# A change to a kernel

A Trainium2 kernel in raw Bass. Each change is traced through the code before it is run; then its result is given, and at the end why.

## The inputs

From the reference program:

~~~python
D_MODEL = 1024
BATCH = 1
SEQ = 512
DEPTH = 1
HEAD_DIM = 64
ATTN_SCALE = HEAD_DIM ** -0.5
SWA_Q_HEADS = 8
SWA_KV_HEADS = 2
SWA_GROUP = SWA_Q_HEADS // SWA_KV_HEADS
SWA_WINDOW = 128
SWA_BLOCK = 128
MOBA_HEADS = 8
MOBA_BLOCK = 256
MOBA_TOPK = 3
MOBA_Q_CHUNK = 32
NUM_BUCKETS = 32
MAX_EXACT = NUM_BUCKETS // 2
MAX_DISTANCE = 2048
N_ATTN_HEADS = SWA_Q_HEADS + MOBA_HEADS
SWA_Q_W = SWA_Q_HEADS * HEAD_DIM
SWA_KV_W = SWA_KV_HEADS * HEAD_DIM
MOBA_W = MOBA_HEADS * HEAD_DIM
N_BRANCHES = 2
IN_WIDTHS = (SWA_Q_W, SWA_KV_W, SWA_KV_W, MOBA_W, MOBA_W, MOBA_W, D_MODEL, D_MODEL)
IN_TOTAL = SWA_Q_W + 2 * SWA_KV_W + 3 * MOBA_W + N_BRANCHES * D_MODEL
D_FF = 4 * D_MODEL
N_MOD = 6
RMS_EPS = 1e-6
DEPTH_2 = 2
N_EVEN = (DEPTH_2 + 1) // 2
N_ODD = DEPTH_2 // 2
MIX_W = D_MODEL
A_WIDTH = MIX_W // 2
A_GROUPS = 8
A_GDIM = A_WIDTH // A_GROUPS
CHUNK = 128
B_WIDTH = MIX_W // 2
B_HEADS = 8
B_HDIM = B_WIDTH // B_HEADS
QBLOCK = 128
C_HEADS = 4
C_V = MIX_W // C_HEADS
def setup_inputs(seed=0):
    out = dict(first_inputs(seed))
    for name, value in second_inputs(seed + 1).items():
        if name != "x":
            out[name + "_2"] = value
    return out
def setup_inputs(seed=0):
    import zlib
    import numpy as np
    out = dict(_drawn_inputs(seed))
    spreads = {}
    factors = {'norm1_g': 7.591,
     'norm2_g': 2.879,
     'attn_sinks': 64.0,
     'sg_ln_g_2': 4.029,
     'sg_ln_b_2': 8.0,
     'sb_q_norm_g_2': 6.675,
     'sb_k_norm_g_2': 6.704,
     'od_conv_b_2': 8.0,
     'od_i_b_2': 64.0,
     'od_out_norm_g_2': 3.662}
    for name, (base, spread) in spreads.items():
        noise = np.random.default_rng([zlib.crc32(name.encode()), seed]).standard_normal(out[name].shape)
        drawn = base * np.exp(spread * noise) if base else spread * noise
        out[name] = jnp.asarray(drawn.astype(out[name].dtype))
    for name, factor in factors.items():
        out[name] = (out[name] * factor).astype(out[name].dtype)
    return out
~~~

## The kernel

This version passes the check below. Parts that the changes do not touch are left out, as marked.

~~~python
import itertools
from contextlib import ExitStack
import numpy as np
import concourse.bass as bass
from concourse import mybir
P = 128
S = 512
KT = 8
F32 = mybir.dt.float32
F32R = mybir.dt.float32r
ALU = mybir.AluOpType
ACT = mybir.ActivationFunctionType
AX = mybir.AxisListType.X
NEG = -1.0e30
EPS = 1e-6
NRAW = 4
NHL = 3
ARENA_N = 16800
COLS = {}
_at = 0
for _name, _n in (("ada_b", 48), ("norm1", 8), ("norm2", 8), ("final", 8), ("mix0", 8), ("mix1", 8),
                  ("mlp0", 8), ("mlp1", 8), ("sinks", 8), ("qn", 1), ("kn", 1), ("convw", 32), ("convb", 8),
                  ("ong", 8), ("ib", 1), ("fb", 1)):
    COLS[_name] = (_at, _at + _n)
    _at += _n
NPAR = _at
CC = {"ident": (0, 128), "ones": (128, 256), "bd": (256, 384), "U": (384, 512), "tri": (512, 640),
# ... lines 28 to 43 stand in the diff
            out += [(tag + "i", 8 * b + n) for n in range(8)] + [(tag + "o", 8 * b + n) for n in range(8)]
        return out
    plan += mlp("m0")
    plan += [("eq", 0), ("ek", 0)] + [("evg", c) for c in range(4)] + [("ev", c) for c in range(4)]
    plan += [(t, n) for n in (1, 2, 3) for t in ("eq", "ek")]
    plan += [("eu", n) for n in range(4)]
    plan += [("ewo", n) for n in range(8)]
    plan += mlp("m1")
    plan += [("og8", 0)] + [("oqk", n) for n in (0, 4, 1, 5, 2, 6, 3, 7)] + [("ov", c) for c in range(8)]
    plan += [("oo", n) for n in range(8)]
    plan += [("owo", n) for n in range(8)]
    plan += mlp("m2")
    return plan
PLAN = chunk_plan()
AT = {key: i for i, key in enumerate(PLAN)}
SPLITS = [key for key in PLAN if key[0] != "ada"]
NO = {key: n for n, key in enumerate(SPLITS)}
ADAS = [key for key in PLAN if key[0] == "ada"]
# ... lines 62 to 72 stand in the diff
PIECES = [(0, 512), (512, 1024), (1024, 1280)]
NORM = (0, 1, 2, 4, 5, 6)
RS = (0, 2, 4, 12, 14, 16)
BRING = {0: 1, 2: 2, 3: 3, 4: 4, 5: 5}
MLP = {"m0": 0, "m1": 32, "m2": 64}
RES = {"wo": 0, "ewo": 8, "owo": 16}
FOLD = {"m0": 0, "ewo": 8, "m1": 16, "owo": 24}
class Sems(dict):
    def __init__(self, make):
        self.make = make
# ... lines 83 to 92 stand in the diff
        def sb(name, shape, dt=F32):
            return ctx.enter_context(nc.sbuf_tensor(name, shape, dt))
        sem = Sems(lambda name: ctx.enter_context(nc.semaphore(name)))
        A, B = [[sb(f"R{b}{p}", [P, KT, S], F32R) for p in "hl"] for b in range(2)]
        WH = sb("WH", [P, NHL, 1024], F32R)
        WL = sb("WL", [P, NHL, 1024], F32R)
        RAW = sb("RAW", [P, NRAW, 1024])
        XT = sb("XT", [P, KT, S])
# ... lines 101 to 104 left out
        TMP = sb("TMP", [P, 4, S])
# ... lines 106 to 109 left out
        PSB = [ctx.enter_context(nc.psum_tensor(f"ps{i}", [P, S], F32)) for i in range(8)]
        def ps(b, lo=0, hi=S):
            return PSB[b][:, lo:hi]
        def pc(name, j=0):
            return par[:, COLS[name][0] + j:COLS[name][0] + j + 1]
# ... lines 115 to 118 left out
        def blocks(ap, n):
            return ap.rearrange("p (a b) -> p a b", a=n)
# ... lines 121 to 124 left out
        class Arena:
            def __init__(self):
                self.at = 0
            def take(self, *shape):
                n = 1
                for d in shape:
                    n *= d
                v = ARENA[:, self.at:self.at + n]
                self.at += n
                assert self.at <= ARENA_N, self.at
                if len(shape) == 2:
                    v = v.rearrange("p (a b) -> p a b", b=shape[1])
                return v
        ones1, ident = cc("ones")[:, 0:1], cc("ident")
        xs, xn = (ARENA[:, o:o + 4096].rearrange("p (a b) -> p a b", b=S) for o in (2560, 9216))
        nrs = NS[:, 7, 0:4]
        ar = Arena()
# ... lines 142 to 148 stand in the diff
        ar = Arena()
        QE, KE, VE, MX, VG = ar.take(4, S), ar.take(4, S), ar.take(4, S), ar.take(4, S), ar.take(4, S)
        LG, LB = CSB[:, 0:512], CSB[:, 512:1024]
        SQ2 = CSB[:, 0:512]
        SW, SBT, st, HN = ar.take(8, 128), ar.take(4, 128), ar.take(4, 16), ar.take(64)
        Z01, SP0, TS = ar.take(2, 1280), ar.take(1280), ar.take(384)
# ... lines 155 to 157 left out
        ar = Arena()
# ... lines 159 to 164 left out
        ar.at = at0
# ... lines 166 to 168 left out
        def rev(q, n):
            v = TR[:, q, 0:n]
            return bass.AP(v.tensor, v.offset + n - 1, [v.ap[0], [-1, n]])
        def mod_col(j):
            return mod[:, j:j + 1]
        def sync(e):
# ... lines 175 to 177 left out
            for i in range(len(PLAN)):
                r = i % NRAW
                if i >= NRAW:
                    before = PLAN[i - NRAW]
                    if before[0] == "ada":
                        e.wait_ge(sem["ada"], ADA_NO[before] + 1)
# ... lines 184 to 186 left out
            for k in range(KT):
                e.wait_ge(sem["mlp_x"], MLP["m2"] + 25 + k)
                e.dma_start(OUT[:, S * k:S * k + S], XT[:, k, :]).then_inc(sem["d_out"], 16)
            e.wait_ge(sem["d_out"], 16 * KT)
        free = {}
        def tensor(e):
            def open_bank(b):
                for name, v in free.pop(b, ()):
                    e.wait_ge(sem[name], v)
# ... lines 196 to 199 left out
            def gemm(jobs, x, ready=None, mid=None, mid_at=5):
                for k in range(KT):
                    if k == mid_at and mid is not None:
                        mid()
                    for key, b, after in jobs:
                        n = NO[key]
                        s = n % NHL
                        if k == 0:
                            e.wait_ge(sem["w_lo"], n + 1)
                            open_bank(b)
                        if ready is not None:
                            e.wait_ge(sem[ready(k)[0]], ready(k)[1])
                        w = slice(128 * k, 128 * k + 128)
                        t = three(b, WH[:, s, w], WL[:, s, w], x[0][:, k, :], x[1][:, k, :], k == 0, k == KT - 1)
                        if k == KT - 1:
                            t.then_inc(sem["mm"])
                for key, b, after in jobs:
                    free[b] = (after,)
# ... lines 218 to 265 left out
            def first_projections():
# ... lines 267 to 270 left out
                for n, (lo, hi) in enumerate(((0, 512), (512, 640))):
                    e.matmul(PSB[2 + n][0:16, 0:hi - lo], rbt[0:32, :], oh[0:32, lo:hi],
                             start=True, stop=True).then_inc(sem["vb_ps"])
                    free[2 + n] = (("vb_sb", n + 1),)
                gemm([(("ka", 0), 0, ("qkv", 5))], A)
                gemm([(("va", 0), 1, ("qkv", 6))], A)
                for c in range(4):
                    vgemm_part("vb", 0, c, A, (2, 3, 4, 5), ("tok", 0))
                e.wait_ge(sem["qkv"], 6)
                for tt in range(4):
# ... lines 281 to 391 stand in the diff
                for n in range(8):
                    i = NO["br", n]
                    s = i % NHL
                    e.wait_ge(sem["w_lo"], i + 1)
                    for half in range(2):
                        b = WIDE[(2 * n + half) % 4]
                        open_bank(b)
                        for k in range(4 * half, 4 * half + 4):
                            if n == 0:
                                e.wait_ge(sem["o_lo"], k + 1)
                            w = slice(128 * k, 128 * k + 128)
                            t = three(b, WH[:, s, w], WL[:, s, w], B[0][:, k, :], B[1][:, k, :], k % 4 == 0, k % 4 == 3)
                        t.then_inc(sem["mm" if half else "br_a"])
# ... lines 405 to 457 left out
            def head_apply(c):
                e.wait_ge(sem["hn"], 3 * c + 3)
                for m, b in ((2 * c, 3), (2 * c + 1, 7)):
                    open_bank(b)
                    for tt in range(4):
                        for r0 in (0, 64):
                            at = 8 * m + 2 * tt + r0 // 64
# ... lines 465 to 468 left out
            def spatial():
                e.wait_ge(sem["sw"], 1)
                for gp in range(4):
                    b = WIDE[(2 + gp) % 4]
                    open_bank(b)
                    for tt in range(4):
                        e.wait_ge(sem["ln2"], 4 * tt + 4)
                        for g in (2 * gp, 2 * gp + 1):
                            r0 = 64 * (g % 2)
# ... lines 478 to 481 left out
            def st_a(h):
                c, r0 = h // 2, 64 * (h % 2)
                e.wait_ge(sem["qkn"], 2 * c + 2)
                parts = [[(i, 128 * i, 128 * i + 128, 128 * i) for i in range(4)],
# ... lines 486 to 511 left out
            def st_c(h):
                r0 = 64 * (h % 2)
# ... lines 514 to 566 left out
            def ml_a(h):
                e.wait_ge(sem["silu"], 2 * h + 2)
                for i in range(4):
                    b, c0 = (2, 3, 6, 6)[i], (0, 0, 64, 320)[i]
# ... lines 571 to 609 left out
            def odd():
# ... lines 611 to 627 left out
                for h, b in enumerate((2, 3, 7, 6)):
                    open_bank(b)
                    at = CC["sel"][0] + 128 * h
# ... lines 631 to 663 left out
        def scalar(e):
            his = iter(range(len(SPLITS)))
            def hi(times=1):
                for n in itertools.islice(his, times):
                    i = AT[SPLITS[n]]
                    e.wait_ge(sem[f"raw{i % NRAW}"], 16 * (i // NRAW + 1))
                    if n >= NHL:
                        e.wait_ge(sem["mm"], n - NHL + 1)
                    e.activation(WH[:, n % NHL, :], RAW[:, i % NRAW, :], ACT.Copy).then_inc(sem["w_hi"])
# ... lines 673 to 679 left out
            def bring(i):
                e.wait_ge(sem["spr"], NORM[i] + 1)
                e.activation(SQ[:], ps(7), ACT.Copy).then_inc(sem["rb"])
            def square(i, k, x_done):
                e.wait_ge(sem[x_done[0]], x_done[1])
                if k == 0:
                    e.activation(SQ[:], XT[:, 0, :], ACT.Square).then_inc(sem["sq"])
# ... lines 687 to 689 left out
                e.activation(TMP[:, k % 4, :], XT[:, k, :], ACT.Square).then_inc(sem["sq"])
            def fold(k, g, x_done):
                e.wait_ge(sem[x_done[0]], x_done[1])
                e.activation(B[0][:, k, :], XT[:, k, :], ACT.Identity, scale=g).then_inc(sem["fhi"])
            def start():
                e.dma_start(CSB[:], bass.AP(CV.tensor, CV.offset, [[0, P], [1, 1024]])).then_inc(sem["d_c"], 16)
# ... lines 696 to 699 left out
                for k in range(KT):
                    e.wait_ge(sem[f"d_x{k - k % 2}"], 16)
                    e.activation(xs[:, k, :], XT[:, k, :], ACT.Square).then_inc(sem["sq"])
# ... lines 703 to 705 left out
                for k in range(KT):
# ... lines 707 to 713 left out
                    e.activation(A[0][:, k, :], TMP[:, k % 4, :], ACT.Copy).then_inc(sem["h1_hi"])
                hi(3)
            def keep(key, dst, b, done):
                e.wait_ge(sem["mm"], NO[key] + 1)
                e.activation(dst, ps(b), ACT.Copy).then_inc(sem[done])
            def first_projections():
# ... lines 720 to 724 left out
                keep(("va", 0), TMP[:, 0, :], 1, "qkv")
                hi(4)
                for tt in range(4):
                    if tt < 3:
                        e.wait_ge(sem["vmm"], tt + 1)
                    else:
                        e.wait_ge(sem["mm"], NO["vb", 3] + 1)
# ... lines 732 to 752 stand in the diff
            def gate_b(n, weights=False):
                keep_b = n % 2 if n < 2 else WIDE[n % 4]
                e.wait_ge(sem["mm"], NO["gb", n] + 1)
                e.activation(GB[:, n, :], ps(keep_b), ACT.Sigmoid).then_inc(sem["gb"])
                if weights:
# ... lines 758 to 789 stand in the diff
            def merge():
                for n in range(8):
                    hi()
                    e.wait_ge(sem["mrg"], 3 * n + 3)
                    e.activation(A[0][:, n, :], TMP[:, 2 * n % 4, :], ACT.Copy).then_inc(sem["br_hi"])
                for k in range(8):
                    square(1, k, ("res_x", RES["wo"] + k + 1))
                    if k:
                        hi(2 if k == 1 else 1)
            def norm2():
                sqrt(NS[:, 1, 0:4], RS[1] + 1)
                for k in range(KT):
# ... lines 802 to 806 left out
                    else:
# ... lines 808 to 810 left out
                        e.activation(B[0][:, k, :], TMP[:, j, :], ACT.Copy).then_inc(sem["h2_hi"])
            def mlp(tag, norm, then=None):
                base = MLP[tag]
                for blk in range(4):
                    for n in range(8):
                        i = 8 * blk + n
                        j, b = i % 4, WIDE[(16 * blk + n) % 4]
                        if norm is None:
# ... lines 819 to 823 left out
                            e.activation(A[0][:, n, :], TMP[:, j, :], ACT.Copy).then_inc(sem["mlp_hi"])
                            if i:
                                hi(2 if i == 1 else 1)
                        else:
# ... lines 828 to 836 left out
                            e.activation(A[0][:, n, :], TMP[:, j, :], ACT.Copy).then_inc(sem["mlp_hi"])
# ... lines 838 to 1072 left out
        def vector(e):
            los, adas = iter(range(len(SPLITS))), iter(ADAS)
            def lo(times=1):
                for n in itertools.islice(los, times):
                    i, s = AT[SPLITS[n]], n % NHL
                    e.wait_ge(sem["w_hi"], n + 1)
                    e.tensor_tensor(WL[:, s, :], RAW[:, i % NRAW, :], r32(WH[:, s, :]),
                                    ALU.subtract).then_inc(sem["w_lo"])
            def ada():
                key = next(adas)
                i, j = AT[key], key[1]
                r, c0 = i % NRAW, COLS["ada_b"][0] + j
                e.wait_ge(sem[f"raw{r}"], 16 * (i // NRAW + 1))
                e.tensor_tensor_reduce(RAW[:, r, :], RAW[:, r, :], CSB[:], 1.0, par[:, c0:c0 + 1], ALU.mult, ALU.add,
                                       mod_col(j)).then_inc(sem["ada"])
            def scale_shift(k):
                ada()
                ada()
                e.wait_ge(sem["ada"], 2 * k + 2)
                e.scalar_tensor_tensor(gs[:, 8 + k:9 + k], mod_col(8 + k), 1.0, pc("norm1", k), ALU.add,
                                       ALU.mult).then_inc(sem["g1"])
            def mean_eps(i, n):
                e.wait_ge(sem["ss"], NORM[i] + 1)
                e.tensor_scalar(n, PSB[6][:, 0:4], 1.0 / 1024, EPS, ALU.mult, ALU.add).then_inc(sem["rs"])
            def rsqrt(i, n):
                e.wait_ge(sem["sqrt"], NORM[i] + 1)
                e.reciprocal(n, n).then_inc(sem["rs"])
# ... lines 1100 to 1102 left out
            def ssq(i, k):
                if k:
                    e.wait_ge(sem["sq"], 8 * i + k + 1)
                    e.wait_ge(sem["ssq"], 7 * i + k - 1)
                    e.tensor_tensor(SQ[:], SQ[:], TMP[:, k % 4, :], ALU.add).then_inc(sem["ssq"])
            def rest(dst, k, src, hi_done, done):
                e.wait_ge(sem[hi_done[0]], hi_done[1])
                e.tensor_tensor(dst[1][:, k, :], src, r32(dst[0][:, k, :]), ALU.subtract).then_inc(sem[done])
# ... lines 1111 to 1114 left out
            def add_x(k, b, done):
                e.tensor_tensor(XT[:, k, :], ps(b), XT[:, k, :], ALU.add).then_inc(sem[done])
            def add_gated(k, b, gate, done):
                e.scalar_tensor_tensor(XT[:, k, :], ps(b), gate, XT[:, k, :], ALU.mult, ALU.add).then_inc(sem[done])
            def start():
                for k in range(1, KT):
# ... lines 1121 to 1123 left out
                    e.tensor_tensor(xs[:, 0, :], xs[:, 0, :], xs[:, k, :], ALU.add).then_inc(sem["ssq"])
# ... lines 1125 to 1133 left out
                rest(A, 7, TMP[:, 3, :], ("h1_hi", 8), "h1_lo7")
                sk = COLS["sinks"][0]
                e.tensor_scalar(nsk, par[:, sk:sk + 8], -1.0, None, ALU.mult).then_inc(sem["nsk"])
                lo(4)
            def first_projections():
                e.wait_ge(sem["d_oh"], 48)
                for n, (c0, c1) in enumerate(((0, 512), (512, 640))):
                    e.wait_ge(sem["vb_ps"], n + 1)
# ... lines 1142 to 1216 stand in the diff
                    j, j2 = 2 * n % 4, (2 * n + 1) % 4
                    b, b2 = WIDE[2 * n % 4], WIDE[(2 * n + 1) % 4]
                    e.wait_ge(sem["br_a"], n + 1)
                    e.wait_ge(sem["ga_s"], n + 1)
                    e.tensor_tensor(TMP[:, j, :], ps(b), XT[:, n, :], ALU.mult).then_inc(sem["mrg"])
                    e.wait_ge(sem["mm"], NO["br", n] + 1)
                    e.wait_ge(sem["gb"], n + 1)
                    e.tensor_tensor(TMP[:, j2, :], ps(b2), GB[:, n, :], ALU.mult).then_inc(sem["mrg"])
                    e.wait_ge(sem["mrg"], 3 * n + 2)
                    e.tensor_tensor(TMP[:, j, :], TMP[:, j, :], TMP[:, j2, :], ALU.add).then_inc(sem["mrg"])
                    rest(A, n, TMP[:, j, :], ("br_hi", n + 1), "br_lo")
                for k in range(8):
                    e.wait_ge(sem["mm"], NO["wo", k] + 1)
# ... lines 1230 to 1234 left out
            def norm2():
                n2 = COLS["norm2"][0]
                e.wait_ge(sem["ada"], 48)
# ... lines 1238 to 1247 left out
                for k in range(0, KT, 2):
                    scaled(k)
                    e.wait_ge(sem["h2_hi"], k + 1)
                    e.scalar_tensor_tensor(B[1][:, k, :], TMP[:, k % 4, :], mod_col(24 + k), r32(B[0][:, k, :]),
                                           ALU.add, ALU.subtract).then_inc(sem["h2_lo"])
# ... lines 1253 to 1271 left out
                                e.wait_ge(sem["rb"], BRING[norm])
# ... lines 1273 to 1325 left out
            def head_norm(c):
                for m in (2 * c, 2 * c + 1):
                    mul, add = (1.0, 64 * EPS) if m % 2 == 0 else (1.0 / 64, EPS)
# ... lines 1329 to 1342 left out
            def st_z(h):
# ... lines 1344 to 1349 left out
                for p, b in ((1, 3), (2, 7)):
                    c0, c1 = PIECES[p]
# ... lines 1352 to 1356 left out
            def st_zd(h):
                Z = ZR[h % 3]
                for p, b in enumerate((2, 3, 7)):
                    c0, c1 = PIECES[p]
# ... lines 1361 to 1372 left out
                e.wait_ge(sem["rb"], BRING[2])
# ... lines 1374 to 1486 left out
            def ml_a(h):
# ... lines 1488 to 1491 left out
                for m, b in enumerate((2, 3, 6)):
                    c0, c1 = ((0, 512), (512, 896), (896, 1280))[m]
                    at = 64 if m == 2 else 0
# ... lines 1495 to 1546 left out
                e.wait_ge(sem["rb"], BRING[4])
# ... lines 1548 to 1600 left out
        def gpsimd(e):
            def x_norm(k):
                e.wait_ge(sem[f"d_x{k - k % 2}"], 16)
                e.tensor_tensor(xn[:, k, :], XT[:, k, :], SQ[:], ALU.mult).then_inc(sem["xn"])
            def low(k):
                e.wait_ge(sem["h1_hi"], k + 1)
                e.tensor_tensor(A[1][:, k, :], TMP[:, k % 4, :], r32(A[0][:, k, :]), ALU.subtract).then_inc(sem["h1_lo"])
            e.wait_ge(sem["rb"], BRING[0])
# ... lines 1609 to 1617 left out
            e.dma_start(oh[0:32, :], OH[0:32]).then_inc(sem["d_oh"], 16)
            e.dma_start(ohm[0:16, :], OH[32:48]).then_inc(sem["d_oh"], 16)
            e.dma_start(rbt[0:32, :], RB).then_inc(sem["d_oh"], 16)
# ... lines 1621 to 1631 stand in the diff
            for k in (1, 3, 5, 7):
                e.wait_ge(sem["h2_hi"], k + 1)
                e.tensor_tensor(B[1][:, k, :], TMP[:, k % 4, :], r32(B[0][:, k, :]),
# ... lines 1635 to 1641 left out
            for h in range(8):
# ... lines 1643 to 1646 left out
                e.tensor_tensor(TS[:, 256:384], L[:, 896:1024], L[:, 384:512], ALU.add).then_inc(sem["ts"])
                e.tensor_tensor(TS[:, 0:128], L[:, 1024:1152], L[:, 256:384], ALU.add).then_inc(sem["ts"])
                e.wait_ge(sem["ts"], 3 * h + 1)
                e.tensor_tensor(TS[:, 128:256], L[:, 1152:1280], TS[:, 256:384], ALU.add).then_inc(sem["ts"])
# ... lines 1651 to 1653 left out
            for h in range(4):
# ... lines 1655 to 1658 left out
                e.tensor_tensor(D, Wq[:, 128:512], Wq[:, 512:896], ALU.add).then_inc(done)
                e.wait_ge(done, 3 * h + 1)
                e.tensor_tensor(D[:, 128:384], D[:, 128:384], Wq[:, 896:1152], ALU.add).then_inc(done)
                e.wait_ge(done, 3 * h + 2)
                e.tensor_tensor(D[:, 256:384], D[:, 256:384], Wq[:, 1152:1280], ALU.add).then_inc(done)
# ... lines 1664 to 1693 left out
def kernel(**inputs):
# ... lines 1695 to 1701 left out
    win, ada = v["w_in"][0], v["ada_w"][0]
# ... lines 1703 to 1716 left out
    plan = chunk_plan()
# ... lines 1718 to 1721 left out
        elif k in cols:
            W[i] = std(cols[k][:, 128 * n:128 * n + 128])
        elif k in downs:
# ... lines 1725 to 1766 left out
~~~

## The check

Each version is built for the chip and then run in the instruction-level simulator with its race detector on. The run must end, and the outputs must be finite and agree with the reference within bounds. A version can fail by a data race, a semaphore race, a deadlock, NaN or inf, wrong values, a read of memory that it has not written, or a refusal by the build. The simulator fills memory that was never written with NaN and refuses most reads of bytes that still belong to an earlier tile.

## Change 1, to the kernel above

~~~diff
--- before.py
+++ after.py
@@ -28,16 +28,20 @@
       "cmask": (640, 768), "sel": (768, 1280), "smask": (1280, 1408), "pick": (1408, 1411)}
 NCON = 1412
 NCON0 = 256
+SIDE = [("qb", n) for n in range(4)] + [("kb", n) for n in range(4)] + [("ga", n) for n in range(8)]
 def chunk_plan():
     plan = [("ada", j + d) for j in range(8) for d in (8, 0)]
     plan[4:4] = [("qa", 0), ("qa", 1), ("qa", 2)]
     plan += [("qa", 3), ("ka", 0), ("va", 0)]
     plan += [("vb", c) for c in range(4)]
-    for n, f in enumerate([("qb", n) for n in range(4)] + [("kb", n) for n in range(4)]
-                          + [("ga", n) for n in range(8)]):
-        plan += [f, ("ada", 16 + 2 * n), ("ada", 17 + 2 * n)]
-    plan += [("gb", n) for n in range(8)]
-    plan += [("br", n) for n in range(8)] + [("wo", n) for n in range(8)]
+    late = iter([("ada", j) for j in range(16, 48)])
+    f = SIDE + [("gb", n) for n in range(8)] + [("br", n) for n in range(8)]
+    plan += f[:2]
+    for n in range(8):
+        plan += [next(late), f[2 * n + 2], next(late), f[2 * n + 3], next(late)]
+    for n in range(18, 26):
+        plan += [next(late), f[n]]
+    plan += f[26:] + [("wo", n) for n in range(8)]
     def mlp(tag):
         out = []
         for b in range(4):
@@ -62,11 +66,13 @@
 ADA_NO = {key: n for n, key in enumerate(ADAS)}
 WIDE = (0, 1, 4, 5)
 OQK = (0, 4, 1, 5, 2, 6, 3, 7)
-STEPS = [("s", h) for h in (0, 4, 1, 5, 2, 6, 3, 7)] + [("m", h) for h in range(8)]
-NS_ = len(STEPS)
-SIDE = [("qb", n) for n in range(4)] + [("kb", n) for n in range(4)] + [("ga", n) for n in range(8)]
+NP = 8
+SWA_TILES = [(e, i) for e in range(2) for i in range(4)]
+MOBA_TILES = [(e, i) for i in (3, 2, 0, 1) for e in range(2)]
 TODO = [(name, n) for n in range(4) for name in ("eq", "ek")]
 MOFF = [0, 128, 384, 768]
+SPT = [0, 128, 384, 640]
+MPT = [0, 512, 1024, 896]
 OFF = [0, 512, 896, 1152]
 WID = [512, 384, 256, 128]
 LATE = {0: (512, 384), 2: (896, 128), 1: (1024, 256)}
@@ -83,10 +89,19 @@
     def __missing__(self, name):
         self[name] = self.make(name)
         return self[name]
-def qk_count(n, i):
-    return 2 * n + (1 if i < 2 else 2) if n < 8 else 16 + 3 * (n - 8) + max(i, 1)
-def tr_count(n, part):
-    return 2 * n + part + 1 if n < 8 else 16 + 3 * (n - 8) + part + 1
+def heads(j):
+    return ("s", (j, j + 4)) if j < 4 else ("m", (2 * j - 8, 2 * j - 7))
+def tiles(j):
+    return SWA_TILES if j < 4 else MOBA_TILES
+def score_at(j, e, i):
+    if j < 4:
+        return 2 + 2 * e + i // 2, 256 * (i % 2), 128 if i == 0 else 256, 256 * i
+    b, c0 = {3: (2 + 2 * e, 0), 2: (3 + 2 * e, 0), 0: (3 + 2 * e, 384), 1: (7, 256 * e)}[i]
+    return b, c0, 128 * (i + 1), MOFF[i]
+def bank_done(j, b):
+    return 8 * j + max(m for m, (e, i) in enumerate(tiles(j)) if score_at(j, e, i)[0] == b) + 1
+def turned(j):
+    return 4 * j if j < 4 else 16 + 5 * (j - 4)
 def build(nc, W, X, CV, PAR, CON, OH, LNG, LNB, SGB, SGW, RB, OUT):
     scr = nc.dram_tensor("bias_scratch", (16, 640), F32)
     with ExitStack() as ctx:
@@ -142,7 +157,8 @@
         QA, KA, QB, KB = ar.take(4, S), ar.take(1, S), ar.take(4, S), ar.take(4, S)
         VA, VB = ar.take(4, 128), ar.take(4, S)
         TR, ER, PT = ar.take(2, S), ar.take(3, 1280), ar.take(2, 1280)
-        sm, nsk = ar.take(3, 32), ar.take(8)
+        sm, nsk = ar.take(4, 32), ar.take(8)
+        ERS = [ER[:, z, :] for z in range(3)] + [TMP[:].rearrange("p a b -> p (a b)")[:, 0:1280]]
         GB = Arena().take(8, S)
         oh, ohm, vbias = (ARENA[:, 13312 + 640 * n:13952 + 640 * n] for n in range(3))
         rbt = ARENA[:, 15232:15248]
@@ -281,111 +297,113 @@
                     t = e.transpose(ps(6, 128 * tt, 128 * tt + 128), TMP[:, 0, 128 * tt:128 * tt + 128], ident)
                 t.then_inc(sem["va_tr"])
                 free[6] = (("va", 1),)
-            def swa_a(n, h):
-                c, r0 = h % 4, 64 * (h // 4)
-                if n == 0:
+            def score(j, e_, i):
+                kind, c = heads(j)[0], j % 4
+                b, c0, w, _ = score_at(j, e_, i)
+                q, k = (QA[:, c, :], KA[:, 0, :]) if kind == "s" else (QB[:, c, :], KB[:, c, :])
+                k0 = max(0, 128 * (i - 1)) if kind == "s" else 0
+                r = slice(64 * e_, 64 * e_ + 64)
+                e.matmul(ps(b, c0, c0 + w), q[r, 128 * i:128 * i + 128], k[r, k0:k0 + w],
+                         start=True, stop=True).then_inc(sem["qk"])
+            def scores(j):
+                if j == 0:
                     e.wait_ge(sem["qkv"], 5)
-                for i in range(4):
-                    b = 2 + i // 2
-                    if i % 2 == 0:
+                if j >= 4:
+                    e.wait_ge(sem["side"], j + 1)
+                if j < 4:
+                    for i in range(4):
+                        if i % 2 == 0:
+                            open_bank(2 + i // 2)
+                            open_bank(4 + i // 2)
+                        score(j, 0, i)
+                        score(j, 1, i)
+                else:
+                    for b in (2, 4):
                         open_bank(b)
-                    k0 = max(0, 128 * (i - 1))
-                    w = 128 * (i + 1) - k0
-                    t = e.matmul(ps(b, 256 * (i % 2), 256 * (i % 2) + w), QA[r0:r0 + 64, c, 128 * i:128 * i + 128],
-                                 KA[r0:r0 + 64, 0, k0:k0 + w], start=True, stop=True)
-                    if i % 2:
-                        t.then_inc(sem["qk"])
-                        free[b] = (("smx", 4 * n + i + 1),)
-            def mb_a(n, h):
-                c, r0 = h // 2, 64 * (h % 2)
-                if h % 2 == 0:
-                    e.wait_ge(sem["side"], c + 5)
-                for i, (b, c0) in enumerate([(2, 0), (2, 128), (3, 0), (7, 0)]):
-                    if i != 1:
+                    score(j, 0, 3)
+                    score(j, 1, 3)
+                    for b in (3, 5):
                         open_bank(b)
-                    w = 128 * (i + 1)
-                    t = e.matmul(ps(b, c0, c0 + w), QB[r0:r0 + 64, c, 128 * i:128 * i + 128], KB[r0:r0 + 64, c, 0:w],
-                                 start=True, stop=True)
-                    if i:
-                        t.then_inc(sem["qk"])
-                        free[b] = (("smx", 4 * n + i + 1),)
-            def swa_b(n):
-                z = n % 3
-                e.wait_ge(sem["pn"], 4 * n + 4)
-                for half in range(2):
-                    b = 4 + half
+                    score(j, 0, 2)
+                    score(j, 1, 2)
+                    open_bank(7)
+                    score(j, 0, 1)
+                    score(j, 1, 0)
+                    score(j, 0, 0)
+                    score(j, 1, 1)
+                for b in (2, 3, 4, 5) if j < 4 else (2, 3, 4, 5, 7):
+                    free[b] = (("smx", bank_done(j, b)),)
+            def turn_swa(j):
+                for m, (e_, half) in enumerate((e_, half) for e_ in range(2) for half in range(2)):
+                    b, E = 2 + m, ERS[2 * (j % 2) + e_]
                     open_bank(b)
                     for i in (2 * half, 2 * half + 1):
                         for jj in range(1 if i == 0 else 2):
-                            c0 = 256 * (i % 2) + 128 * jj
-                            t = e.transpose(ps(b, c0, c0 + 128),
-                                            ER[:, z, 256 * i + 128 * jj:256 * i + 128 * jj + 128], ident)
+                            c0 = SPT[i] - (0 if half == 0 else SPT[2]) + 128 * jj
+                            t = e.transpose(ps(b, c0, c0 + 128), E[:, 256 * i + 128 * jj:256 * i + 128 * jj + 128],
+                                            ident)
                     t.then_inc(sem["tr"])
-                    free[b] = (("ptA", 2 * n + 2),) if half == 0 else (("ptD", n + 1),)
-            def turn(n, b, group, after):
-                z = n % 3
-                open_bank(b)
-                for m, (i, jb) in enumerate((i, jb) for jb in group for i in range(jb, 4)):
-                    t = e.transpose(ps(b, 128 * m, 128 * m + 128),
-                                    ER[:, z, MOFF[i] + 128 * jb:MOFF[i] + 128 * jb + 128], ident)
-                t.then_inc(sem["tr"])
-                free[b] = (after,)
-            def swa_c(n, h):
-                q, r0 = n % 2, 64 * (h // 4)
-                e.wait_ge(sem["ptA"], 2 * n + 2)
-                e.wait_ge(sem["ptD"], n + 1)
-                if n == 0:
+                    free[b] = (("ptA", turned(j) + m + 1),)
+            def turn_moba(j):
+                groups = [(2, ((0, 0),)), (3, ((0, 1), (0, 3))), (4, ((1, 0),)), (5, ((1, 1), (1, 3))),
+                          (7, ((0, 2), (1, 2)))]
+                for m, (b, parts) in enumerate(groups):
+                    open_bank(b)
+                    c0 = 0
+                    for e_, jb in parts:
+                        for i in range(jb, 4):
+                            at = MOFF[i] + 128 * jb
+                            t = e.transpose(ps(b, c0, c0 + 128), ERS[2 * (j % 2) + e_][:, at:at + 128], ident)
+                            c0 += 128
+                    t.then_inc(sem["tr"])
+                    free[b] = (("ptA", turned(j) + m + 1),)
+            def values(j):
+                kind, hs = heads(j)
+                e.wait_ge(sem["ptA"], turned(j + 1))
+                if j == 0:
                     e.wait_ge(sem["va"], 1)
-                open_bank(6)
-                for i in range(4):
-                    js = [0] if i == 0 else [i - 1, i]
-                    for m, jb in enumerate(js):
-                        t = e.matmul(PSB[6][r0:r0 + 64, 128 * i:128 * i + 128], VA[:, jb, r0:r0 + 64],
-                                     PT[:, q, 256 * i + 128 * m:256 * i + 128 * m + 128],
-                                     start=(m == 0), stop=(m == len(js) - 1))
-                t.then_inc(sem["pv"])
-            def mb_c(n, h):
-                q, r0 = n % 2, 64 * (h % 2)
-                e.wait_ge(sem["ptA"], 2 * n + 2)
-                e.wait_ge(sem["ptD"], n + 1)
-                if h == 0:
+                if j == 4:
                     e.wait_ge(sem["tok"], 4)
                 open_bank(6)
-                for jb in range(4):
-                    t = e.matmul(PSB[6][r0:r0 + 64, 128 * jb:512], VB[:, jb, 64 * h:64 * h + 64],
-                                 PT[:, q, OFF[jb]:OFF[jb] + WID[jb]], start=(jb == 0), stop=(jb == 3))
+                if kind == "s":
+                    for i in range(4):
+                        js = [0] if i == 0 else [i - 1, i]
+                        for m, jb in enumerate(js):
+                            for e_ in range(2):
+                                at = SPT[i] + 128 * m
+                                t = e.matmul(PSB[6][64 * e_:64 * e_ + 64, 128 * i:128 * i + 128],
+                                             VA[:, jb, 64 * e_:64 * e_ + 64], PT[:, e_, at:at + 128],
+                                             start=(m == 0), stop=(m == len(js) - 1))
+                else:
+                    for jb in range(4):
+                        for e_, h in enumerate(hs):
+                            t = e.matmul(PSB[6][64 * e_:64 * e_ + 64, 128 * jb:512], VB[:, jb, 64 * h:64 * h + 64],
+                                         PT[:, e_, MPT[jb]:MPT[jb] + WID[jb]], start=(jb == 0), stop=(jb == 3))
                 t.then_inc(sem["pv"])
+                free[6] = (("o_lo", j + 1),)
             def gb(n):
                 gemm([(("gb", n), n % 2 if n < 2 else WIDE[n % 4], ("gb", n + 1))], A)
             def attention():
                 e.wait_ge(sem["d_con2"], 16)
-                for n in range(NS_ + 2):
-                    p = n - 2
+                for n in range(NP + 1):
+                    p = n - 1
+                    if n < NP:
+                        scores(n)
+                        gemm([(SIDE[2 * n], 0, ("side", 2 * n + 1))], A)
+                    else:
+                        gb(0)
                     if p >= 0:
-                        if STEPS[p][0] == "s":
-                            swa_b(p)
+                        e.wait_ge(sem["pn"], 8 * p + 8)
+                        if p < 4:
+                            turn_swa(p)
                         else:
-                            e.wait_ge(sem["pn"], 4 * p + 4)
-                            turn(p, 4, (0,), ("ptA", 2 * p + 1))
-                            turn(p, 5, (1,), ("ptD", p + 1))
-                    if n < NS_:
-                        if STEPS[n][0] == "s":
-                            swa_a(n, STEPS[n][1])
-                        else:
-                            mb_a(n, STEPS[n][1])
-                    if p >= 0 and STEPS[p][0] == "m":
-                        turn(p, 4, (2, 3), ("ptA", 2 * p + 2))
-                    if n < NS_:
-                        gemm([(SIDE[n], n % 2, ("side", n + 1))], A)
+                            turn_moba(p)
+                    if n < NP:
+                        gemm([(SIDE[2 * n + 1], 1, ("side", 2 * n + 2))], A)
                     else:
-                        gb(n - NS_)
+                        gb(1)
                     if p >= 0:
-                        if STEPS[p][0] == "s":
-                            swa_c(p, STEPS[p][1])
-                        else:
-                            mb_c(p, STEPS[p][1])
-                        if p % 2:
-                            free[6] = (("o_lo", p // 2 + 1),)
+                        values(p)
                 for n in range(2, 8):
                     gb(n)
             def merge():
@@ -732,21 +750,35 @@
                     e.activation(VB[:, tt, :], ps(2 + tt), ACT.Copy).then_inc(sem["tok"])
                 e.wait_ge(sem["va_tr"], 1)
                 e.activation(VA.rearrange("p a b -> p (a b)"), ps(6), ACT.Copy).then_inc(sem["va"])
-            def softmax(n):
-                z, swa = n % 3, n < 8
-                for i in range(4):
-                    off, w = (256 * i, 128 if i == 0 else 256) if swa else (MOFF[i], 128 * (i + 1))
-                    E = ER[:, z, off:off + w]
-                    e.wait_ge(sem["smx"], 4 * n + i + 1)
+            def softmax(j):
+                for m, (e_, i) in enumerate(tiles(j)):
+                    z, (_, _, w, off) = 2 * (j % 2) + e_, score_at(j, e_, i)
+                    E = ERS[z][:, off:off + w]
+                    e.wait_ge(sem["smx"], 8 * j + m + 1)
                     e.activation(E, E, ACT.Exp, bias=sm[:, z, i:i + 1], scale=-1.0,
                                  accum_out=sm[:, z, 8 + i:9 + i]).then_inc(sem["exp"])
-            def pt_copy(n, part, dst, src):
-                e.wait_ge(sem["tr"], tr_count(n, part))
-                if n >= 2:
-                    e.wait_ge(sem["pv"], n - 1)
+            def sinks(j):
+                z = 2 * (j % 2)
+                e.wait_ge(sem["dn"], 4 * j + 2)
+                e.activation(sm[:, z:z + 2, 16:20], sm[:, z:z + 2, 16:20], ACT.Exp).then_inc(sem["skx"])
+            def pt_copy(j, m, dst, src):
+                e.wait_ge(sem["tr"], turned(j) + m + 1)
+                if m == 0:
+                    if j:
+                        e.wait_ge(sem["pv"], j)
+                    else:
+                        e.wait_ge(sem["d_scr"], 16)
+                e.activation(dst, src, ACT.Copy).then_inc(sem["ptA"])
+            def pt_copies(j):
+                if j < 4:
+                    for e_ in range(2):
+                        pt_copy(j, 2 * e_, PT[:, e_, 0:384], ps(2 + 2 * e_, 0, 384))
+                        pt_copy(j, 2 * e_ + 1, PT[:, e_, 384:896], ps(3 + 2 * e_))
                 else:
-                    e.wait_ge(sem["d_scr"], 16)
-                e.activation(dst, src, ACT.Copy).then_inc(sem["ptA"])
+                    for e_ in range(2):
+                        pt_copy(j, 2 * e_, PT[:, e_, 0:512], ps(2 + 2 * e_))
+                        pt_copy(j, 2 * e_ + 1, PT[:, e_, 512:1024], ps(3 + 2 * e_))
+                    pt_copy(j, 4, PT[:, :, 1024:1280], blocks(ps(7), 2))
             def close(dst, pv):
                 e.wait_ge(sem[pv[0]], pv[1])
                 e.activation(dst, ps(6), ACT.Copy).then_inc(sem["o_hi"])
@@ -758,32 +790,30 @@
                     hi()
                 e.wait_ge(sem["side"], n + 9)
                 e.activation(XT[:, n, :], XT[:, n, :], ACT.Sigmoid).then_inc(sem["ga_s"])
+            def side(n):
+                name, j = SIDE[n]
+                dst = {"qb": QB, "kb": KB, "ga": XT}[name][:, j, :]
+                keep((name, j), dst, n % 2, "side")
             def attention():
-                for n in range(NS_ + 2):
-                    p, q = n - 2, n % 2
-                    if p >= 0 and p < 8:
-                        pt_copy(p, 0, PT[:, q, 0:128], ps(4, 0, 128))
-                        pt_copy(p, 0, PT[:, q, 256:512], ps(4, 256, 512))
-                    elif p >= 8:
-                        pt_copy(p, 0, PT[:, q, 0:512], ps(4))
-                    if 1 <= n <= 8:
-                        z = (n - 1) % 3
-                        e.wait_ge(sem["dn"], 3 * (n - 1) + 1)
-                        e.activation(sm[:, z, 16:20], sm[:, z, 16:20], ACT.Exp).then_inc(sem["skx"])
-                    if n < NS_:
+                for n in range(NP + 1):
+                    if n < NP:
                         softmax(n)
-                    if p >= 8:
-                        pt_copy(p, 2, PT[:, q, 896:1280], ps(4, 0, 384))
-                    if n < NS_:
-                        hi(0 if n == 0 else 2 if n == NS_ - 1 else 1)
-                        name, j = SIDE[n]
-                        dst = {"qb": QB, "kb": KB, "ga": XT}[name][:, j, :]
-                        keep((name, j), dst, n % 2, "side")
+                        if n < 4:
+                            sinks(n)
+                        hi()
+                        side(2 * n)
                     else:
                         hi()
-                        gate_b(n - NS_)
-                    if p >= 0 and p % 2:
-                        close(B[0][:, p // 2, :], ("pv", p + 1))
+                        gate_b(0)
+                    if n:
+                        pt_copies(n - 1)
+                    hi()
+                    if n < NP:
+                        side(2 * n + 1)
+                    else:
+                        gate_b(1)
+                    if n:
+                        close(B[0][:, n - 1, :], ("pv", n))
                 hi()
                 for n in range(2, 8):
                     gate_b(n, True)
@@ -1142,75 +1172,74 @@
                     e.tensor_tensor(vbias[0:16, c0:c1], PSB[2 + n][0:16, 0:c1 - c0], ohm[0:16, c0:c1],
                                     ALU.add).then_inc(sem["vb_sb"])
                 lo(5)
-            def softmax(n):
-                kind, h = STEPS[n]
-                q, z = n % 2, n % 3
-                e.wait_ge(sem[f"d_T{q}"], 16 * (n // 2 + 1))
-                if n < 3:
+            def softmax(j):
+                kind, hs = heads(j)
+                for e_ in range(2):
+                    e.wait_ge(sem[f"d_T{e_}"], 16 * (j + 1))
+                if j < 2:
                     e.wait_ge(sem["nrm0"], 8)
                     e.wait_ge(sem["d_scr"], 16)
                     e.wait_ge(sem["nsk"], 1)
                 else:
-                    e.wait_ge(sem["tr"], tr_count(n - 3, 1 if n - 3 < 8 else 2))
-                for i in range(4):
-                    e.wait_ge(sem["qk"], qk_count(n, i))
+                    e.wait_ge(sem["tr"], turned(j - 1))
+                for m, (e_, i) in enumerate(tiles(j)):
+                    z, (b, c0, w, off) = 2 * (j % 2) + e_, score_at(j, e_, i)
                     if kind == "s":
-                        b, c0, off, w, init = 2 + i // 2, 256 * (i % 2), 256 * i, 128 if i == 0 else 256, nsk[:, h:h + 1]
+                        e.wait_ge(sem["qk"], 8 * j + 2 * (i | 1) + e_ + 1)
+                        init = nsk[:, hs[e_]:hs[e_] + 1]
                     else:
-                        b, c0 = [(2, 0), (2, 128), (3, 0), (7, 0)][i]
-                        off, w, init = MOFF[i], 128 * (i + 1), 3.0e38
-                    e.tensor_tensor_reduce(ER[:, z, off:off + w], ps(b, c0, c0 + w), rev(q, w), -0.125, init, ALU.add,
-                                           ALU.min, sm[:, z, i:i + 1]).then_inc(sem["smx"])
-            def swa_n(n):
-                z, h = n % 3, STEPS[n][1]
-                sk = pc("sinks", h)
-                e.wait_ge(sem["smx"], 4 * n + 4)
-                e.tensor_scalar(sm[:, z, 16:20], sm[:, z, 0:4], sk, None, ALU.add).then_inc(sem["dn"])
-                e.wait_ge(sem["exp"], 4 * n + 4)
-                e.wait_ge(sem["skx"], n + 1)
-                e.tensor_tensor(sm[:, z, 16:20], sm[:, z, 16:20], sm[:, z, 8:12], ALU.add).then_inc(sem["dn"])
-                e.wait_ge(sem["dn"], 3 * n + 2)
-                e.reciprocal(sm[:, z, 20:24], sm[:, z, 16:20]).then_inc(sem["dn"])
-                e.wait_ge(sem["dn"], 3 * n + 3)
-                for i in range(4):
-                    E = ER[:, z, 256 * i:256 * i + (128 if i == 0 else 256)]
+                        e.wait_ge(sem["qk"], 8 * j + {3: 1 + e_, 2: 7 - e_, 0: 7 - e_, 1: 8}[i])
+                        init = 3.0e38
+                    e.tensor_tensor_reduce(ERS[z][:, off:off + w], ps(b, c0, c0 + w), rev(e_, w), -0.125, init,
+                                           ALU.add, ALU.min, sm[:, z, i:i + 1]).then_inc(sem["smx"])
+            def swa_sinks(j):
+                for e_, h in enumerate(heads(j)[1]):
+                    z = 2 * (j % 2) + e_
+                    e.wait_ge(sem["smx"], 8 * j + 8)
+                    e.tensor_scalar(sm[:, z, 16:20], sm[:, z, 0:4], pc("sinks", h), None, ALU.add).then_inc(sem["dn"])
+            def scale_all(j):
+                for e_, i in tiles(j):
+                    z, (_, _, w, off) = 2 * (j % 2) + e_, score_at(j, e_, i)
+                    E = ERS[z][:, off:off + w]
                     e.tensor_scalar(E, E, sm[:, z, 20 + i:21 + i], None, ALU.mult).then_inc(sem["pn"])
-            def mb_n(n):
-                z = n % 3
-                e.wait_ge(sem["exp"], 4 * n + 4)
-                e.reciprocal(sm[:, z, 20:24], sm[:, z, 8:12]).then_inc(sem["dn"])
-                e.wait_ge(sem["dn"], 24 + n - 7)
-                for i in range(4):
-                    E = ER[:, z, MOFF[i]:MOFF[i] + 128 * (i + 1)]
-                    e.tensor_scalar(E, E, sm[:, z, 20 + i:21 + i], None, ALU.mult).then_inc(sem["pn"])
-            def pt_copy(n):
-                q = n % 2
-                lo_, w = (512, 512) if n < 8 else (512, 384)
-                e.wait_ge(sem["tr"], tr_count(n, 1))
-                if n >= 2:
-                    e.wait_ge(sem["pv"], n - 1)
-                else:
-                    e.wait_ge(sem["d_scr"], 16)
-                e.tensor_copy(PT[:, q, lo_:lo_ + w], ps(5, 0, w)).then_inc(sem["ptD"])
+            def swa_n(j):
+                m = sm[:, 2 * (j % 2):2 * (j % 2) + 2, :]
+                e.wait_ge(sem["exp"], 8 * j + 8)
+                e.wait_ge(sem["skx"], j + 1)
+                e.tensor_tensor(m[:, :, 16:20], m[:, :, 16:20], m[:, :, 8:12], ALU.add).then_inc(sem["dn"])
+                e.wait_ge(sem["dn"], 4 * j + 3)
+                e.reciprocal(m[:, :, 20:24], m[:, :, 16:20]).then_inc(sem["dn"])
+                e.wait_ge(sem["dn"], 4 * j + 4)
+                scale_all(j)
+            def mb_n(j):
+                m = sm[:, 2 * (j % 2):2 * (j % 2) + 2, :]
+                e.wait_ge(sem["exp"], 8 * j + 8)
+                e.reciprocal(m[:, :, 20:24], m[:, :, 8:12]).then_inc(sem["dn"])
+                e.wait_ge(sem["dn"], 16 + j - 3)
+                scale_all(j)
             def close(m, dst, k):
                 e.wait_ge(sem["o_hi"], m + 1)
                 e.tensor_tensor(dst[1][:, k, :], ps(6), r32(dst[0][:, k, :]), ALU.subtract).then_inc(sem["o_lo"])
             def attention():
-                for n in range(NS_ + 2):
-                    p = n - 2
-                    if p >= 0:
-                        pt_copy(p)
-                    if 1 <= n <= NS_:
-                        (swa_n if n - 1 < 8 else mb_n)(n - 1)
-                    if n < NS_:
+                for n in range(NP + 1):
+                    if n < NP:
                         softmax(n)
-                    lo(0 if n == 0 else 2 if n == NS_ - 1 else 1)
-                    if n < NS_:
+                        if n < 4:
+                            swa_sinks(n)
+                    ada()
+                    lo()
+                    if n < NP:
+                        (swa_n if n < 4 else mb_n)(n)
+                    ada()
+                    lo()
+                    if n < NP:
                         ada()
-                        ada()
-                    if p >= 0 and p % 2:
-                        close(p // 2, B, p // 2)
-                lo(7)
+                    if n:
+                        close(n - 1, B, n - 1)
+                for n in range(6):
+                    ada()
+                    lo()
+                lo()
             def merge():
                 for n in range(8):
                     lo()
@@ -1621,11 +1650,13 @@
             e.wait_ge(sem["vb_sb"], 2)
             e.dma_start(scr.ap(), vbias[0:16, :]).then_inc(sem["d_scr"], 16)
             e.wait_ge(sem["d_scr"], 16)
-            for n, (kind, h) in enumerate(STEPS):
-                q, gh, w = n % 2, h if kind == "s" else 8 + h, 256 if kind == "s" else 512
-                if n >= 2:
-                    e.wait_ge(sem["smx"], 4 * (n - 1))
-                e.dma_start(TR[:, q, 0:w], bass.AP(scr, 640 * gh, [[1, P], [1, w]])).then_inc(sem[f"d_T{q}"], 16)
+            for j in range(NP):
+                kind, hs = heads(j)
+                if j:
+                    e.wait_ge(sem["smx"], 8 * j)
+                for e_, h in enumerate(hs):
+                    gh, w = (h, 256) if kind == "s" else (8 + h, 512)
+                    e.dma_start(TR[:, e_, 0:w], bass.AP(scr, 640 * gh, [[1, P], [1, w]])).then_inc(sem[f"d_T{e_}"], 16)
             for n in range(8):
                 e.wait_ge(sem["mrg"], 3 * n + 1)
                 e.dma_start(XT[:, n, :], X[:, S * n:S * n + S]).then_inc(sem[f"d_r{n}"], 16)
~~~

### Trace

1. Hunks in order.
- Plan: `SIDE` moves up; weight chunks and "ada" chunks interleave differently.
- Constants and helpers: `SPT`, `MPT`, `heads`, `tiles`, `score_at`, `bank_done`, `turned`.
- Arena: `sm` grows from 3 to 4 slots, `ERS[3]` aliases `TMP`.
- Tensor: pairs of heads; banks 2-5 and 7 for scores and transposes, 6 for values, 0/1 for side gemms; `qk`, `tr`, `pv`.
- Scalar: `softmax`, `sinks`, all `PT` copies; `exp`, `skx`, `ptA`, `side`, `o_hi`.
- Vector: `smx`, `dn`, `pn`, `ada`, `w_lo`, `o_lo`; `ptD` is gone.
- GpSimd: two `TR` loads per pair on `d_T0`, `d_T1`.

2. Plan counts. f holds 16+8+8=32 chunks. f[0], f[1] come first; eight trips use 24 adas and f[2..17]; eight more use 8 adas and f[18..25]; then f[26:]. That makes 32 late adas, j=16..47, 48 in all, as `wait_ge(sem["ada"], 48)` needs. Vector: 8 trips × 3 adas, 2 in trip 8, then 6: 32. Its `lo` calls: 18+6+1=25; the old ones were 0+14+2+2+7=25. Scalar `hi`: 18+1+6 against an old 0+14+2+2+1+6=25, with `gate_b(n, True)` unchanged. Later phases start at the same split.

3. Can the 4-slot raw ring or 3-slot split ring lock? Some earlier `lo` calls are in left-out lines. If f[0] and f[1] are already split, trip n runs ada, f[2n+2], ada, f[2n+3], ada, exactly the plan's order. If only f[0] is, each `lo` lags one chunk, and a lag of one still fits four raw slots. In the first case, `hi` of f[2n+2] is split 12+2n and needs `mm` 10+2n, ending with f[2n-1] of the trip before; `hi` of f[2n+3] needs f[2n], whose gemm stands before the turn in trip n. In trip 8, f18 needs f15 and f19 needs gb0; after it f20 needs gb1; `gate_b(7)` reads gb7 before its own `hi` of f26, which needs gb7. No cycle here.

4. Arena: 2048+512+2048+2048=6656; VA 512, VB 2048 give 9216; TR 10240; ER 14080; PT 16640; `sm` 4×32 gives 16768; `nsk` 16776, within 16800. `oh`, `ohm`, `vbias`, `rbt` lie at 13312-15248 under ER and PT: vector waits `d_scr` for j<2, and scalar's first copy waits `d_scr` as well.

5. Who still uses `TMP` when `ERS[3]` is first written, at j=1, e=1? Vector waits `qk` at least 8+2. That matmul follows the VA transposes on TensorE, and matmuls complete in order by the Trainium skill's TensorE page. Tensor waited `qkv` 6 for the scalar write of `TMP[:, 0]`, and its gemms consumed every low half made from `TMP`. At the end, merge writes `TMP` after `br_a`, which follows turn 7 on the same queue. The alias is ordered on both sides.

6. Score counts. SWA issues i=0..3, e=0,1, number 2i+e+1. Vector waits `8*j+2*(i|1)+e_+1`, so both tiles of a bank are written before it reads: i=0,e=0 waits 3, bank 2. MoBA issues (0,3),(1,3),(0,2),(1,2),(0,1),(1,0),(0,0),(1,1). Waits are 1,2 for banks 2,4; 7 for bank 3; 6 for bank 5; 8 for bank 7. Each covers the last write to its bank. `bank_done` takes the last vector tile, e.g. j=0 bank 2 gives 2.

7. Do two row tiles meet in one bank? SWA keeps e=0 in 2,3 and e=1 in 4,5. MoBA puts (0,1) and (1,1) both in bank 7, rows 0-63 and 64-127. The PSUM page says different row tiles must not write one bank at once. Between them stands `score(j, 0, 0)`, on the same rows as the first; it must follow (0,1) through those rows, and starts and ends are in program order, so (1,1) begins after (0,1) has streamed. Its drain margin is left by that 128-column matmul. This narrows the risk rather than adding a semaphore.

8. Transposes. SWA: half 0 fills columns 0:384, half 1 fills 0:512; copies go to PT 0:384 and 384:896, and `SPT` 0,128,384,640 matches. MoBA: bank 2 has jb0; bank 3 has jb1 (384) then jb3 (128), landing at 512 and 896; bank 7 has both jb2 groups of 256, landing at 1024. `MPT` agrees. `tr` and `ptA` rise by 4 then 5, matching `turned`, with `turned(4)`=16. PT reuse: only m=0 waits `pv`≥j, and the later copies follow on strict-FIFO ScalarE.

9. Values. Bank 6 now takes two interleaved groups, partitions 0-63 and 64-127. Would one start clear the other's bits? The zero region is bank × written quadrants: 0,1 against 2,3, independent. Both use all 128 rows, so they are column tiles, which may share a bank. Scalar then vector read it through `pv`, `o_hi`, and tensor reopens on `o_lo` j+1.

10. Softmax state. `dn` gains 2+2 per SWA pair: scalar waits 4j+2, vector 4j+3 and 4j+4; MoBA waits 16+j-3, first 17. `exp`, `pn`, `smx` rise 8 per pair. ER parity: `softmax(j)` waits `turned(j-1)`, meaning pair j-2 has been transposed. `sm` slot reuse at j+2 follows vector's own `exp` wait for j.

11. TR: GpSimd reloads only after `smx` 8j, by which time vector has met `d_T` 16j on both semaphores; one load per semaphore is in flight. QB and KB: `side` j+1 covers KB chunk j-4.

12. Trip deadlock at n=4: scores wait `ptA` of pair 2, made in scalar trip 3; turn 3 waits `pn` 32 from vector trip 3 and `smx` of pair 4; vector's second `lo` waits a `hi` placed after pair 3's copies, which need that turn. The chain runs forward. In trip 8 turn 7 uses bank waits left by scores 7.

13. No failure follows from the printed lines. The riskiest new access is the shared bank 7, closed by the interposed `score(j, 0, 0)` and the wait for 8; next is `ERS[3]` over `TMP`, closed by the `qk` wait and `br_a`. The forecast is that the check passes, with some residue for a row-tile conflict or a left-out line.

Verdict before the run: it passes the check (chance of passing: 77 in 100).

### Result

The version failed with a data race.

~~~text
PsumBankConflict: PSUM bank conflict (core 0): PE WRITE(ps7) and the earlier PE WRITE(ps7) both use PSUM bank 7, partitions 0-31, and nothing orders them: the earlier instruction is PE instruction #567 and engine PE is only synchronized with PE instructions through #524. PSUM collision: two Tensor Engine matmuls from different row tiles (stationary operands at SBUF partitions 0 and 64, tiling mode 64x128) write the same PSUM bank quadrant (partitions 0-127 and 0-127) without ordering. The PE array runs different row tiles of one tiling mode concurrently; on trn2 this is NRT error 1004 (PSUM_COLLISION) at 4 or more fp32 columns per matmul and silently wrong sums at 1-2 columns.
Prior Instruction I-6513 :  PE Matmult wait:S[rb]>=1 out=[dt.float32@ps7_set:[[512, 128], [1, 256]]] in=[dt.float32@ARENA_set+4608:[[16800, 64], [1, 256]], dt.float32@ARENA_set+2688:[[16800, 64], [1, 128]]] start_tensor_calc=True stop_tensor_calc=True tile_size=(64, 128) tile_position=(0, 0)  update:S[qk]++1
Current Instruction I-6516 :  PE Matmult out=[dt.float32@ps7_set+256:[[512, 128], [1, 256]]] in=[dt.float32@ARENA_set+1079808:[[16800, 64], [1, 256]], dt.float32@ARENA_set+1077888:[[16800, 64], [1, 128]]] start_tensor_calc=True stop_tensor_calc=True tile_size=(64, 128) tile_position=(64, 0)  update:S[qk]++1
~~~

## Trying a fix

The message pairs I-6513 with I-6516, three matmuls apart. Column offsets 2688 and 4608 are `QB` block 0 from column 128 and `KB` block 0, so they are `score(4, 0, 1)` and `score(4, 1, 1)`, at tile positions (0, 0) and (64, 0). The new `score_at` puts both in bank 7, columns 0 and 256. Step 7 saw the pair but let `score(j, 0, 0)` stand in for completion; program order does not order two row tiles' PSUM writes to one bank quadrant in one tiling mode. Each pair from 4 to 7 repeats this. A repair that keeps the layout must make TensorE wait until the first write is complete. `score(j, 0, 1)` is the fifth `qk` increment of its pair, so `8 * j + 5` before `score(j, 1, 1)` supplies that and keeps the layout. The other score banks each take one `e_`; transposes and value products use all 128 rows.

~~~diff
--- before.py
+++ after.py
@@ -331,4 +331,5 @@
                     score(j, 1, 0)
                     score(j, 0, 0)
+                    e.wait_ge(sem["qk"], 8 * j + 5)
                     score(j, 1, 1)
                 for b in (2, 3, 4, 5) if j < 4 else (2, 3, 4, 5, 7):
~~~

The wait orders the second row tile's write to bank 7 after the first one's completion. Its count needs only increments already issued on TensorE, so it cannot deadlock, and increments six and seven follow the counted ones on the same engine. No space or total changes. The remaining risk is a later fault in the pair pipeline, the `TMP` alias or left-out lines that this race hid; the printed counts give no sign of one. Chance of passing: 86 in 100.

The patched version passed the check.

The run confirms that waiting on `qk` for `8 * j + 5` closes the reported race and that no other fault shows in the check; the patched version was not run on a chip. The patch cures the fault: it orders completion of the first bank 7 write before the second. It gives up the freedom to issue `score(j, 1, 1)` earlier. The same wait could stand before `score(j, 0, 0)`, holding back one more matmul.

## Why change 1 failed

The Trainium skill's PSUM page says that different row tiles may not access one PSUM bank at the same time, and that software must synchronize them. In the old kernel `mb_a` scored one head per step, and the next head reopened bank 7 through `smx`. In the changed kernel nothing orders the completion of `score(j, 0, 1)` before `score(j, 1, 1)`. Whether the two writes would overlap behind `score(j, 0, 0)` was not run on a chip.

The trace in hindsight. Step 7 had the pair and the rule, then dismissed both with "Its drain margin is left by that 128-column matmul". The Trainium skill's TensorE page gives matmuls ordered starts and ends, but lets different row tiles run concurrently about 4 ns apart: `score(j, 1, 1)` need only start after `score(j, 0, 0)` starts, not after it finishes. An inferred timing margin is not the synchronization that the rule demands.

Step 13 is also false in saying that no failure follows from the printed lines, and in citing "the wait for 8": that `qk` wait is on the vector queue and guards the reader, not one writer against the other. The patched version puts a wait on the TensorE queue itself.

Step 12's last sentence is false too, though harmless: in trip 7 `turn_moba(6)` pops the `smx` waits that `scores(7)` left and sets its own, so `turn_moba(7)` opens its banks on `ptA` of pair 6.

To carry over. When a change interleaves two heads whose operands sit at partitions 0 and 64, list the PSUM bank and the 32-partition quadrants of every matmul by row tile. Where both row tiles, in one tiling mode, write the same quadrant of a bank, the later write needs a wait that follows the completion of the earlier one, directly or through a reader, or an explicit drain on TensorE between them, and an intervening matmul is neither.
